# A change to a kernel

A Trainium2 kernel in Tile. Each change is traced through the code before it is run; then its result is given, and at the end why.

## The inputs

From the reference program:

~~~python
D_MODEL = 2048
BATCH = 1
SEQ = 256
DEPTH = 2
N_EVEN = (DEPTH + 1) // 2
N_ODD = DEPTH // 2
SSD_WIDTH = D_MODEL
SSD_HEAD_DIM = 64
SSD_HEADS = SSD_WIDTH // SSD_HEAD_DIM
SSD_GROUPS = 4
SSD_STATE = 128
SSD_CONV = 4
SSD_CHUNK = 256
SSD_CONV_DIM = SSD_WIDTH + 2 * SSD_GROUPS * SSD_STATE
ATT_HEADS = 16
ATT_HEAD_DIM = 128
ATT_WIDTH = ATT_HEADS * ATT_HEAD_DIM
MOBA_BLOCK = 256
MOBA_TOPK = 3
MOBA_Q_CHUNK = 64
ROPE_THETA = 500000.0
ROPE_DIM = ATT_HEAD_DIM // 4
_Z_END = SSD_WIDTH
_XBC_END = _Z_END + SSD_CONV_DIM
_DT_END = _XBC_END + SSD_HEADS
_Q_END = _DT_END + ATT_WIDTH
_K_END = _Q_END + ATT_WIDTH
_V_END = _K_END + ATT_WIDTH
IN0_WIDTH = _V_END + ATT_WIDTH
SPLITS0 = (_Z_END, _XBC_END, _DT_END, _Q_END, _K_END, _V_END)
MIX0_WIDTH = SSD_WIDTH + ATT_WIDTH
S5_WIDTH = D_MODEL
S5_GROUP = 16
S5_GROUPS = S5_WIDTH // S5_GROUP
S5_STATE = 64
S5_SCAN_CHUNK = 128
S5_C_STD = 0.5
DEEPNORM_ALPHA = (2 * DEPTH) ** 0.25
DEEPNORM_BETA = (8 * DEPTH) ** -0.25
~~~

The reference program's inputs, by name, type and shape:

~~~text
x: float32 [1, 256, 2048]
in0_w: float32 [1, 2048, 13344]
conv_w: float32 [1, 4, 3072]
conv_b: float32 [1, 3072]
dt_bias: float32 [1, 32]
a_log: float32 [1, 32]
ssd_d: float32 [1, 32]
ssd_norm_g: float32 [1, 2048]
out0_w: float32 [1, 4096, 2048]
in1_w: float32 [1, 2048, 4096]
s5_lam_re: float32 [1, 128, 64]
s5_lam_im: float32 [1, 128, 64]
s5_log_dt: float32 [1, 128]
s5_b_re: float32 [1, 128, 64, 16]
s5_b_im: float32 [1, 128, 64, 16]
s5_c_re: float32 [1, 128, 16, 64]
s5_c_im: float32 [1, 128, 16, 64]
s5_d: float32 [1, 2048]
glu_w: float32 [1, 2048, 4096]
out1_w: float32 [1, 2048, 2048]
ln_g: float32 [2, 2048]
ln_b: float32 [2, 2048]
~~~

## The kernel

This version passes the check below. Parts that the changes do not touch are left out, as marked.

~~~python
import math
from collections import deque
from contextlib import ExitStack
import numpy as np
import concourse.bass as bass
from concourse import mybir
F32 = mybir.dt.float32
F32R = mybir.dt.float32r
AF = mybir.ActivationFunctionType
OP = mybir.AluOpType
PSUM = bass.MemoryType.PSUM
DRAM = bass.MemoryType.DRAM
P = 128
S = 256
D = 2048
KT = D // P
UK = 2
CU = KT // UK
ALPHA = 4.0 ** 0.25
NKEEP = 6
WARM0 = 70
WARM1 = 60
EPS = 1e-5
NEG = -1e30
SCALE = 128.0 ** -0.5
MAGIC = 12582912.0
# ... lines 27 to 29 left out
PI_LIM = 3.1415925
SLOT = np.array([[8 * (q // 4) + 4 * (q % 2) + 2 * ((q // 2 % 2) ^ h) + q // 2 % 2 for q in range(64)] for h in range(2)])
GORDER = [16 * h + p + 8 * i for h in range(8) for p in range(8) for i in range(2)]
class Pair(list):
    def __init__(self, both, parts):
        super().__init__(parts)
        self.both = both
CONST = {}
PARAM = {}
def _fields(table, spec):
    at = 0
    for name, n in spec:
        table[name] = (at, at + n)
        at += n
    return at
NCONST = _fields(CONST, [("ident", 128), ("causal", 256), ("tril", 128), ("shift", 384),
                         ("kmask", 16), ("sgn", 2), ("rope", 256), ("sel", 32)])
NPARAM = _fields(PARAM, [("convw", 96), ("convb", 24), ("normg", 16), ("ln0g", 16), ("ln0b", 16),
                         ("ssdd", 32), ("dtb", 1), ("alog", 1), ("s5d", 64)])
def _constants():
    c = np.zeros((P, NCONST), np.float32)
    def put(name, a):
        lo, hi = CONST[name]
        c[: a.shape[0], lo:hi] = a.reshape(a.shape[0], -1)
# ... lines 54 to 73 left out
    put("sel", np.tile(np.eye(32, dtype=np.float32), (2, 1)))
    return c
def _chunk(w):
    k, n = w.shape
    return w.reshape(k // (UK * P), UK, P, n // 512, 512).transpose(3, 0, 2, 1, 4).reshape(-1, P, UK * 512)
# ... lines 79 to 108 left out
    def put(name, m):
        lo, hi = PARAM[name]
        pr[: m.shape[0], lo:hi] = m.reshape(m.shape[0], -1)
# ... lines 112 to 120 left out
    def two(m):
        m = np.broadcast_to(m, (128, 64))[GORDER]
        dup = np.concatenate([m.T, m.T], 0)
        pair = m[SLOT].transpose(0, 2, 1).reshape(P, 64)
        return np.concatenate([dup, pair, pair], 1)
# ... lines 126 to 138 left out
def trunk(tc, io, out):
    nc = tc.nc
    V, A, G, T = nc.vector, nc.scalar, nc.gpsimd, nc.tensor
    count = [0]
    def nm(s):
        count[0] += 1
        return f"{s}_{count[0]}"
    with ExitStack() as top:
        enter = top.enter_context
        cst = enter(tc.tile_pool(name="cst", bufs=1))
        slot = enter(tc.tile_pool(name="slot", bufs=1))
        st = enter(tc.tile_pool(name="st", bufs=4))
        main = enter(tc.tile_pool(name="main", bufs=1, space=PSUM))
        dram = enter(tc.tile_pool(name="dram", bufs=1, space=DRAM))
        ct = cst.tile([P, NCONST], F32, name="consts")
        pt = cst.tile([P, NPARAM], F32, name="params")
        def C(name):
            lo, hi = CONST[name]
            return ct[:, lo:hi]
        def PR(name):
            lo, hi = PARAM[name]
            return pt[:, lo:hi]
        ident = C("ident")
        def aux():
            return auxp.tile([P, 512], F32, tag="aux", name=nm("aux"))
        def big(tag, shape, dt=F32):
            return slot.tile(shape, dt, tag=tag, name=nm(tag))
        units = []
        for name in ("wi0", "wo0", "wi1", "wglu", "wo1"):
            units += [io[name][i] for i in range(io[name].shape[0])]
        ready = {}
        nsplit = [0]
        early = {}
        last = {}
        keep = [None, range(0)]
        def split_to(i):
            while nsplit[0] <= min(i, len(units) - 1):
                n = nsplit[0]
                if n in early:
                    early.pop(n)()
                raw = st.tile([P, UK, 512], F32, tag="raw", name=nm("raw"))
                if n == 0:
                    wh = st.tile([P, UK, 512], F32R, tag="wh", name=nm("wh"))
                    wl = st.tile([P, UK, 512], F32R, tag="wl", name=nm("wl"))
                    for k in range(UK):
                        xpart(k)
                        nc.sync.dma_start(raw[:, k, :], units[n][:, k * 512 : k * 512 + 512])
                        A.activation(wh[:, k, :], raw[:, k, :], AF.Copy)
                        V.tensor_tensor(wl[:, k, :], raw[:, k, :], wh[:, k, :].bitcast(F32), op=OP.subtract)
                    ready[n] = (wh, wl)
                    nsplit[0] += 1
                    continue
                nc.sync.dma_start(raw.rearrange("p k n -> p (k n)"), units[n])
                pool, th, tl = (keep[0], f"wh{n % 8}", f"wl{n % 8}") if n in keep[1] else (st, "wh", "wl")
                wh = pool.tile([P, UK, 512], F32R, tag=th, name=nm("wh"))
                last["a"] = A.activation(wh, raw, AF.Copy)
                wl = pool.tile([P, UK, 512], F32R, tag=tl, name=nm("wl"))
                last["v"] = V.tensor_tensor(wl, raw, wh.bitcast(F32), op=OP.subtract)
                ready[n] = (wh, wl)
                nsplit[0] += 1
        jobs = deque()
        back = deque()
        goal = [0, 0.0]
        unit = [0]
        turnno = [0]
        def pump(left):
            n = -(-len(jobs) // max(left, 1))
            for _ in range(n):
                jobs.popleft()()
            if back:
                goal[1] += len(back) / max(goal[0] - unit[0], 1)
            while back and goal[1] >= 1.0:
                back.popleft()()
                goal[1] -= 1.0
        def drain():
            while jobs:
                jobs.popleft()()
        def finish():
            while back:
                back.popleft()()
            goal[1] = 0.0
        def banks():
            turnno[0] += 1
            both = main.tile([P, 2, 512], F32, tag=f"m{turnno[0] % 2}", name=nm("main"))
            return Pair(both, [both[:, o, :] for o in range(2)])
        def xmm(ps, o, wpair, j, hk, start, stop):
            (xh, xl), k = hk
            wh, wl = wpair
            sl = slice(o * P, o * P + P)
            for i, (l, r) in enumerate(((xh, wh), (xh, wl), (xl, wh))):
                T.matmul(ps[o], l[:, k, sl], r[:, j, :], start=start and i == 0, stop=stop and i == 2)
        def wmm(ps, u, nu, hl, wpair):
            pv = [p.rearrange("p (f n) -> p f n", n=S) for p in ps]
            wh, wl = wpair
            steps = [(j, o) for j in range(UK) for o in range(4)]
            if u == nu - 1:
                steps = [(j, o) for o in range(4) for j in range(UK)]
            for j, o in steps:
                first, end = u == 0 and j == 0, u == nu - 1 and j == UK - 1
                (xh, xl), k = hl(u * UK + j)
                sl = slice(o * P, o * P + P)
                for i, (l, r) in enumerate(((wh, xh), (wh, xl), (wl, xh))):
                    T.matmul(pv[o // 2][:, o % 2, :], l[:, j, sl], r[:, k, :],
                             start=first and i == 0 and o % 2 == 0, stop=end and i == 2 and o % 2 == 1,
                             skip_group_check=True)
        def product(kind, hl, nu=CU, prelude=None):
            ps = banks()
            for u in range(nu):
                if prelude:
                    prelude(u)
                split_to(unit[0] + 3)
                wpair = ready.pop(unit[0])
                if kind == "w":
                    wmm(ps, u, nu, hl, wpair)
                else:
                    last = u == nu - 1
                    steps = [(j, o) for o in range(2) for j in range(UK)] if last else [(j, o) for j in range(UK) for o in range(2)]
                    for j, o in steps:
                        xmm(ps, o, wpair, j, hl(u * UK + j), u == 0 and j == 0, last and j == UK - 1)
                unit[0] += 1
                pump(nu - 1 - u)
            return ps
        def product_pair(hl, between, after):
            pss = [banks(), banks()]
            for lo, hi in ((0, CU - 2), (CU - 2, CU)):
                for n, ps in enumerate(pss):
                    for u in range(lo, hi):
                        split_to(unit[0] + 3)
                        wpair = ready.pop(unit[0])
                        for j in range(UK):
                            for o in range(2):
                                xmm(ps, o, wpair, j, hl(u * UK + j), u == 0 and j == 0, u == CU - 1 and j == UK - 1)
                        unit[0] += 1
                        pump(hi - 1 - u)
                    if hi == CU:
# ... lines 274 to 276 left out
        def product_apart(hl, nu, nk, after):
            ps = banks()
            for u in range(nu - nk):
                split_to(unit[0] + 3 + u)
                wpair = ready.pop(unit[0])
                for j in range(UK):
                    for o in range(2):
                        xmm(ps, o, wpair, j, hl(u * UK + j), u == 0 and j == 0, False)
                unit[0] += 1
                pump(nu - nk - 1 - u)
            drain()
            base = unit[0]
            for o in range(2):
                for i in range(nk):
# ... lines 291 to 298 left out
            for i in range(nk):
                ready.pop(base + i)
            unit[0] += nk
        def transpose4(dst, srcs):
            for i, s in enumerate(srcs):
                T.transpose(dst[:, i * P : i * P + P], s, ident)
        idle = cst.tile([P, 64], F32R, name="idle")
        G.memset(idle.bitcast(F32), 0.0)
        def warm(n):
            px = aux()
            for i in range(n):
                T.matmul(px[:64, 0:64], idle, idle, start=i == 0, stop=i == n - 1)
        xh = big("A", [P, KT, S], F32R)
        xl = big("B", [P, KT, S], F32R)
        wb = [dram.tile([P, 1792], F32, name=f"wb{b}") for b in range(16)]
        rho = cst.tile([P, 64], F32, name="rho")
        mr0 = cst.tile([P, 2, 4], F32, name="mr0")
        mr1 = cst.tile([P, 2, 4], F32, name="mr1")
        st0 = cst.tile([P, 2, 4, 6], F32, name="st0")
        st1 = cst.tile([P, 2, 4, 6], F32, name="st1")
        ax = enter(ExitStack())
        auxp = ax.enter_context(tc.tile_pool(name="auxp", bufs=4, space=PSUM))
        with ExitStack() as l0:
            wk = l0.enter_context(tc.tile_pool(name="wk", bufs=1))
            pp = l0.enter_context(tc.tile_pool(name="pp", bufs=1))
            def a4(shape, dt=F32):
                return wk.tile(shape, dt, tag="a4", bufs=6, name=nm("a4"))
            def b3(shape):
                return wk.tile(shape, F32, tag="b3", bufs=4, name=nm("b3"))
            def c2(shape):
                return wk.tile(shape, F32, tag="c2", bufs=3, name=nm("c2"))
            def xpiece(i):
                def go():
                    xr = a4([P, UK, S])
                    nc.sync.dma_start(xr, io["xt"][:, UK * i : UK * i + UK, :])
                    ks = slice(UK * i, UK * i + UK)
                    A.activation(xh[:, ks, :], xr, AF.Copy)
                    V.tensor_tensor(xl[:, ks, :], xr, xh[:, ks, :].bitcast(F32), op=OP.subtract)
                    if i == 5:
                        nc.sync.dma_start(ct, io["consts"])
                        nc.sync.dma_start(pt, io["params"])
                return go
            for i in range(1, CU):
                early[i] = xpiece(i)
            def xpart(k):
                xr = a4([P, S])
                nc.sync.dma_start(xr, io["xt"][:, k, :])
                A.activation(xh[:, k, :], xr, AF.Copy)
                V.tensor_tensor(xl[:, k, :], xr, xh[:, k, :].bitcast(F32), op=OP.subtract)
            warm(WARM0)
            def xhl(k):
                return (xh, xl), k
            hdt = {}
            def dt_mm():
                wdt = a4([P, KT, 32])
                nc.sync.dma_start(wdt, io["wdt"])
                wdp = wk.tile([P, KT, 64], F32R, tag="a4", bufs=6, name="wdp")
                A.activation(wdp[:, :, 0:32], wdt, AF.Copy)
                V.tensor_tensor(wdp[:, :, 32:64], wdt, wdp[:, :, 0:32].bitcast(F32), op=OP.subtract)
                pdt = hdt["p"] = aux()[:64, :S]
                for k in range(KT):
                    T.matmul(pdt, wdp[:, k, :], xh[:, k, :], start=k == 0, stop=False, skip_group_check=True)
                    T.matmul(pdt[:32], wdp[:, k, 0:32], xl[:, k, :], start=False, stop=k == KT - 1, skip_group_check=True)
            cumhl = wk.tile([P, S], F32R, name="cumhl")
            sel = cst.tile([P, 32], F32R, name="sel")
            G.memset(cumhl[64:128, :].bitcast(F32), 0.0)
            dts = wk.tile([P, 2, 32], F32, name="dts")
            cums = wk.tile([P, 2, 32], F32, name="cums")
            def dt_jobs():
                h = {}
                def soft1():
                    A.activation(sel, C("sel"), AF.Copy)
                    dw = wk.tile([32, 4, S], F32, tag="a4", bufs=6, name="dw")
                    ew = wk.tile([32, 4, S], F32, tag="a4", bufs=6, name="ew")
                    h["d"] = [dw[:, i, :] for i in range(4)]
                    h["e"] = [ew[:, i, :] for i in range(4)]
                    sx, na, e, r = h["d"]
                    A.activation(na, hdt["p"][32:64, :], AF.Copy)
                    V.scalar_tensor_tensor(sx, hdt["p"][0:32, :], PR("dtb")[:32, :], na, op0=OP.add, op1=OP.add)
                    V.scalar_tensor_tensor(na, sx, -1.0, sx, op0=OP.mult, op1=OP.min)
                    A.activation(e, na, AF.Exp)
                    V.tensor_scalar(r, e, 2.0, None, op0=OP.add)
                    V.reciprocal(r, r)
                def soft2():
                    sx, na, e, r = h["d"]
                    u, w2, pl, dtv = h["e"]
                    G.tensor_tensor(u, e, r, op=OP.mult)
                    G.tensor_tensor(w2, u, u, op=OP.mult)
                    G.tensor_scalar(pl, w2, 1.0 / 17, None, op0=OP.mult)
                    for k in range(7, 4, -1):
                        G.tensor_scalar(pl, pl, 1.0 / (2 * k + 1), None, op0=OP.add)
                        G.tensor_tensor(pl, pl, w2, op=OP.mult)
                def soft3():
                    u, w2, pl, dtv = h["e"]
                    for k in range(4, -1, -1):
                        G.tensor_scalar(pl, pl, 1.0 / (2 * k + 1), None, op0=OP.add)
                        G.tensor_tensor(pl, pl, w2 if k else u, op=OP.mult)
                def soft4():
                    sx, na, e, r = h["d"]
                    u, w2, pl, dtv = h["e"]
                    V.tensor_scalar(sx, sx, 0.0, None, op0=OP.max)
                    V.scalar_tensor_tensor(dtv, pl, 2.0, sx, op0=OP.mult, op1=OP.add)
                    ea = wk.tile([32, 1], F32, name="ea")
                    A.activation(ea, PR("alog")[:32, :], AF.Exp)
                    V.tensor_scalar(na, dtv, ea, -1.0, op0=OP.mult, op1=OP.mult)
                    V.memset(e, 1.0)
                    V.tensor_tensor_scan(r, e, na, 0.0, op0=OP.mult, op1=OP.add)
                    A.activation(cumhl[0:32, :], r, AF.Copy)
                    V.tensor_tensor(cumhl[32:64, :], r, cumhl[0:32, :].bitcast(F32), op=OP.subtract)
                def turn():
                    sx, na, e, r = h["d"]
                    u, w2, pl, dtv = h["e"]
                    px = aux()
                    for t in range(2):
                        T.transpose(px[:, t * 32 : t * 32 + 32], dtv[:, t * P : t * P + P], ident[:32, :32])
                        T.transpose(px[:, 64 + t * 32 : 96 + t * 32], r[:, t * P : t * P + P], ident[:32, :32])
                    A.activation(dts.rearrange("p t h -> p (t h)"), px[:, 0:64], AF.Copy)
                    A.activation(cums.rearrange("p t h -> p (t h)"), px[:, 64:128], AF.Copy)
                return [soft1, soft2, soft3, soft4, turn]
            cw = PR("convw").rearrange("p (f k) -> p f k", k=4)
# ... lines 419 to 421 left out
                def tap(f):
                    def go():
                        src = ps[f // 2][:, (f % 2) * S : (f % 2) * S + S]
                        A.activation(acc[:, f, :], src, AF.Identity, bias=cb[:, ft + f : ft + f + 1], scale=cw[:, ft + f, 3:4])
                        for k in (2, 1, 0):
                            sh = 3 - k
                            V.scalar_tensor_tensor(acc[:, f, sh:], src[:, : S - sh], cw[:, ft + f, k : k + 1], acc[:, f, sh:],
                                                   op0=OP.mult, op1=OP.add)
                    return go
# ... lines 431 to 444 left out
            def cb_job(g):
                def go():
                    px = aux()
                    T.matmul(px[:, 0:256], bT[:, g, 0:P], cT[:, g, :], start=True, stop=True)
                    T.matmul(px[:, 256:384], bT[:, g, P:S], cT[:, g, P:S], start=True, stop=True)
                    V.tensor_tensor(cbm[:, g, 0:128], px[:, 0:128], C("tril"), op=OP.mult)
                    A.activation(cbm[:, g, 128:256], px[:, 128:256], AF.Copy)
                    V.tensor_tensor(cbm[:, g, 256:384], px[:, 256:384], C("tril"), op=OP.mult)
                return go
# ... lines 454 to 458 left out
            lam = pp.tile([P, 2, 128, 3], F32, name="lam")
            lap = pp.tile([P, 2, 64, 4], F32, name="lap")
            wri = pp.tile([P, 2, 128], F32, name="wri")
            phi = pp.tile([P, 2, 64], F32, name="phi")
            sgn = C("sgn")[:, 0:1]
            nsg = C("sgn")[:, 1:2]
            def trig_job():
# ... lines 466 to 475 left out
                V.tensor_scalar(kk, th, 1.0 / (2 * math.pi), MAGIC, op0=OP.mult, op1=OP.add)
                V.tensor_scalar(kk, kk, MAGIC, None, op0=OP.subtract)
                for cc in (PI_C1, PI_C2, PI_C3):
                    V.scalar_tensor_tensor(th, kk, -cc, th, op0=OP.mult, op1=OP.add)
                V.tensor_scalar(th, th, PI_LIM, -PI_LIM, op0=OP.min, op1=OP.max)
                A.activation(sn, th, AF.Sin)
                A.activation(sh, th, AF.Sin, scale=0.5)
# ... lines 483 to 490 left out
            def table_job():
# ... lines 492 to 495 left out
                V.tensor_tensor(em, em, co, op=OP.mult)
                V.tensor_tensor(em, em, sh, op=OP.subtract)
                li = sh
                V.tensor_tensor(li, ex, sn, op=OP.mult)
# ... lines 500 to 510 left out
                V.tensor_tensor(th, em, im, op=OP.mult)
                V.tensor_tensor(wi, wi, th, op=OP.subtract)
                V.scalar_tensor_tensor(wi, wi, sgn, t0, op0=OP.mult, op1=OP.mult)
                V.tensor_copy(lam[:, 0, :, 0], lr)
# ... lines 515 to 549 left out
            def block_jobs(b):
                h = {}
                gs = slice(8 * b, 8 * b + 8)
                def bars():
                    bc = h["bc"] = pp.tile([P, 4, 8, 16], F32, tag="bc", name=nm("bc"))
                    nc.sync.dma_start(bc.rearrange("p a g m -> p (a g m)"), io["s5bc"][b].rearrange("p a g m -> p (a g m)"))
                    bb = h["bb"] = pp.tile([P, 3, 8, 16], F32, tag="bb", name=nm("bb"))
                    tm = pp.tile([P, 512], F32, tag="tm", name=nm("tm"))
# ... lines 558 to 567 left out
                def lk(i, k):
                    return lam[:, i, gs, k - 1].unsqueeze(2).to_broadcast([P, 8, 16])
                def fk(i):
                    return lap[:, i, 4 * b : 4 * b + 4, :].unsqueeze(2).to_broadcast([P, 4, 16, 4])
                def efs():
                    bc, bb = h["bc"], h["bb"]
                    et = h["et"] = pp.tile([P, 8, 16, 4], F32, tag="et", name=nm("et"))
                    tm = pp.tile([P, 8, 16, 4], F32, tag="tm", name=nm("tm"))
                    ob = h["ob"] = pp.tile([P, 1024], F32, tag="ob", bufs=2, name=nm("ob"))
# ... lines 577 to 582 left out
                    for r in range(2):
                        fv = ob[:, 512 + 256 * r : 768 + 256 * r].rearrange("p (g m t) -> p g m t", g=4, m=16)
                        tm = pp.tile([P, 4, 16, 4], F32, tag="tm", name=nm("tm"))
# ... lines 586 to 588 left out
                def pes():
# ... lines 590 to 600 left out
                    if b % 2 == 0:
                        ktp[0] = pp.tile([P, 8, 16], F32, tag="kt", name=nm("kt"))
# ... lines 603 to 607 left out
                def mts():
                    kf = ktp[0].rearrange("p a m -> p (a m)")
                    pm = aux()
                    om = pp.tile([P, 512], F32, tag="om", name=nm("om"))
                    for j in range(3):
                        T.matmul(pm[:, j * 128 : j * 128 + 128], C("shift")[:, j * P : j * P + P], kf, start=True, stop=True)
                    mv = om.rearrange("p (k t) -> p t k", t=4)
                    V.tensor_copy(mv[:, 3, :], kf)
                    for j in range(3):
                        A.activation(mv[:, 2 - j, :], pm[:, j * 128 : j * 128 + 128], AF.Copy)
                    for i in range(2):
                        nc.gpsimd.dma_start(wb[b - 1 + i][:, 1024:1280], om[:, 256 * i : 256 * i + 256])
# ... lines 620 to 623 left out
            def xs_jobs(ps, j):
                xT = a4([P, 4, S])
                conv_jobs(ps, 8 + 4 * j, xT)
                def back(t):
                    def go():
                        px = aux()
                        transpose4(px, [xT[:, f, t * P : t * P + P] for f in range(4)])
                        A.activation(xs[:, t, 512 * j : 512 * j + 512], px, AF.Copy)
                    return go
                while held:
                    jobs.append(held.popleft())
                held.extend([back(0), back(1)])
# ... lines 636 to 640 left out
            ssq = wk.tile([P, S], F32, name="ssq")
            ones = wk.tile([P, P], F32, name="ones")
# ... lines 643 to 648 left out
                def bcast():
                    d["px"] = aux()
                    for i, h in heads:
                        T.matmul(d["px"][:, i * 256 : i * 256 + 256], sel[:, h : h + 1].to_broadcast([P, P]), cumhl, start=True, stop=True)
                def decay():
                    df = d["df"] = b3([P, 2, 384])
                    for i, h in heads:
                        pc = d["px"][:, i * 256 : i * 256 + 256]
                        A.activation(df[:, i, 0:256], pc, AF.Relu, bias=cums[:, 0, h : h + 1], scale=-1.0)
                        A.activation(df[:, i, 256:384], pc[:, 128:256], AF.Relu, bias=cums[:, 1, h : h + 1], scale=-1.0)
                    A.activation(df, df, AF.Exp, scale=-1.0)
                def weigh():
                    df = d["df"]
                    for i, h in heads:
                        V.scalar_tensor_tensor(df[:, i, 0:256], df[:, i, 0:256], dts[:, 0, h : h + 1], cbm[:, g, 0:256],
                                               op0=OP.mult, op1=OP.mult)
                        V.scalar_tensor_tensor(df[:, i, 256:384], df[:, i, 256:384], dts[:, 1, h : h + 1], cbm[:, g, 256:384],
                                               op0=OP.mult, op1=OP.mult)
                        dg = df[:, i, :].rearrange("p (b n) -> p b n", b=3)[:, 0:3:2, :]
                        V.scalar_tensor_tensor(dg, ident.unsqueeze(1).to_broadcast([P, 2, P]), PR("ssdd")[:, h : h + 1], dg,
                                               op0=OP.mult, op1=OP.add)
                def apply():
                    if k % 2 == 0:
                        pairy[0] = aux()
                    y = d["y"] = pairy[0]
                    df = d["df"]
                    yp = y[:, (k % 2) * S : (k % 2) * S + S]
                    for i, h in heads:
                        xc = slice(64 * h, 64 * h + 64)
                        yo = yp[64 * i : 64 * i + 64, :]
                        T.matmul(yo, xs[:, 0, xc], df[:, i, 0:256], start=True, stop=False)
                        T.matmul(yo[:, 128:256], xs[:, 1, xc], df[:, i, 256:384], start=False, stop=True)
                def comb():
                    if k % 2 == 1:
                        sv = sz[:, k - 1 : k + 1, :].rearrange("p f n -> p (f n)")
                        V.tensor_tensor(sv, d["y"], sv, op=OP.mult)
                        jk = c2([P, 2, S])
                        A.activation(jk.rearrange("p f n -> p (f n)"), sv, AF.Square)
                        for f in range(2):
                            G.tensor_tensor(ssq, ssq, jk[:, f, :], op=OP.add)
                return [bcast, decay, weigh, apply, comb]
            pairy = [None]
            def skewed(lists):
                n = max(len(x) for x in lists)
                out = []
                for t in range(len(lists) + n - 1):
                    fs = [lists[t - s][s] for s in range(n - 1, -1, -1) if 0 <= t - s < len(lists) and s < len(lists[t - s])]
                    out.append(lambda fs=fs: [f() for f in fs])
                return out
            def rms_job():
                px = aux()[:, 0:S]
                T.matmul(px, ones, ssq, start=True, stop=True)
                V.tensor_scalar(ssq, px, 1.0 / D, EPS, op0=OP.mult, op1=OP.add)
                A.activation(ssq, ssq, AF.Sqrt)
                V.reciprocal(ssq, ssq)
            def scale_job(f):
                def go():
                    for ft in (f, f + 1):
                        V.scalar_tensor_tensor(sz[:, ft, :], sz[:, ft, :], PR("normg")[:, ft : ft + 1], ssq, op0=OP.mult, op1=OP.mult)
                return go
# ... lines 709 to 720 left out
            def rope_jobs(ps, dst):
                def rot(i):
                    def go():
                        pv = ps[i].rearrange("p (f n) -> p f n", n=S)
                        q = dst[:, 2 * i : 2 * i + 2, :]
                        tm = b3([64, 2, S])
                        A.activation(q[64:128], pv[64:128], AF.Copy)
                        V.tensor_tensor(q[0:64], pv[0:64], cosb, op=OP.mult)
                        V.tensor_tensor(tm[0:32], pv[32:64], sinb[32:64], op=OP.mult)
                        V.tensor_tensor(tm[32:64], pv[0:32], sinb[0:32], op=OP.mult)
                        G.tensor_tensor(q[0:64], q[0:64], tm, op=OP.add)
                    return go
                jobs.extend([rot(0), rot(1)])
            def attn_jobs(g, qT, kT, v, sg):
                for hp in range(2):
                    hold = {}
                    def score(i, hp=hp, hold=hold):
                        def go():
                            h = 2 * hp + i
                            if i == 0:
                                hold["sn"] = b3([P, 2, 384])
                                hold["mx"] = wk.tile([P, 4], F32, tag="mx", bufs=2, name=nm("mx"))
                                hold["sm"] = wk.tile([P, 4], F32, tag="sm", bufs=2, name=nm("sm"))
# ... lines 744 to 748 left out
                            V.tensor_tensor_reduce(out=sn[:, i, 0:128], in0=px[:, 0:128], in1=C("causal")[:, 128:256], scale=-SCALE,
                                                   scalar=-NEG, op0=OP.add, op1=OP.min, accum_out=m0)
                            V.tensor_tensor_reduce(out=sn[:, i, 128:384], in0=px[:, 128:384], in1=C("causal"), scale=-SCALE,
                                                   scalar=-NEG, op0=OP.add, op1=OP.min, accum_out=m1)
                            A.activation(sn[:, i, 0:128], sn[:, i, 0:128], AF.Exp, scale=-1.0, bias=m0, accum_out=sm[:, 2 * i : 2 * i + 1])
                            A.activation(sn[:, i, 128:384], sn[:, i, 128:384], AF.Exp, scale=-1.0, bias=m1,
                                         accum_out=sm[:, 2 * i + 1 : 2 * i + 2])
                        return go
                    def turn(i, hp=hp, hold=hold):
                        def go():
                            sn = hold["sn"]
                            if i == 0:
                                hold["pT"] = b3([P, 2, 384])
                            sm = hold["sm"][:, 2 * i : 2 * i + 2]
                            V.reciprocal(sm, sm)
                            V.tensor_scalar(sn[:, i, 0:128], sn[:, i, 0:128], sm[:, 0:1], None, op0=OP.mult)
                            V.tensor_scalar(sn[:, i, 128:384], sn[:, i, 128:384], sm[:, 1:2], None, op0=OP.mult)
                            px = aux()
                            transpose4(px, [sn[:, i, n * P : n * P + P] for n in range(3)])
                            A.activation(hold["pT"][:, i, :], px[:, 0:384], AF.Copy)
                        return go
                    def pv(hp=hp, hold=hold):
# ... lines 771 to 784 left out
                        V.tensor_tensor(sv, px.rearrange("p (i n) -> p i n", i=2), sv, op=OP.mult)
                        A.activation(ybh[:, f : f + 2, :], sv, AF.Copy)
                        V.tensor_tensor(ybl[:, f : f + 2, :], sv, ybh[:, f : f + 2, :].bitcast(F32), op=OP.subtract)
                    jobs.extend([score(0), score(1), turn(0), turn(1), pv])
            for g in range(4):
# ... lines 790 to 796 left out
                v = a4([P, 2, 512])
                jobs.extend([lambda ps=ps, v=v, t=t: A.activation(v[:, t, :], ps[t], AF.Copy) for t in range(2)])
                if g == 0:
                    finish()
                    back.append(rms_job)
                    back.extend([scale_job(2 * f) for f in range(8)])
                    for b in range(16):
                        back.extend(block_jobs(b))
                    goal[0] = unit[0] + 13 * CU + 6 * CU
                ps = product("w", xhl)
                sg = a4([P, 4, S])
# ... lines 808 to 812 left out
            def ya_job(i):
                def go():
                    fs = slice(4 * i, 4 * i + 4)
                    A.activation(yah[:, fs, :], sz[:, fs, :], AF.Copy)
                    V.tensor_tensor(yal[:, fs, :], sz[:, fs, :], yah[:, fs, :].bitcast(F32), op=OP.subtract)
                return go
            for i in range(4):
                jobs.insert(3 * i, ya_job(i))
            def mixhl(k):
                if k < 12:
                    return (yb["h"], yb["l"]), k
                if k < 28:
                    return (yah, yal), k - 12
                return (yb["h"], yb["l"]), k - 16
            def tailhl(k):
                return ((yb["h"], yb["l"]), k) if k < 16 else ((yah, yal), k - 16)
            x1 = {}
            def res0(xr, ps, j, ts):
                t0, t1 = ts[0], ts[-1] + 1
                nc.sync.dma_start(xr[:, t0:t1, :], io["xn"][j][:, t0:t1, :])
                for t in ts:
                    dst = x1[0][:, t, 512 * j : 512 * j + 512]
                    V.scalar_tensor_tensor(dst, xr[:, t, :], ALPHA, ps[t], op0=OP.mult, op1=OP.add)
                    V.bn_stats(st0[:, t, j, :], dst)
# ... lines 837 to 845 left out
        def lnrow(i):
            return io["lnr"][i : i + 1, :].to_broadcast([P, D])
        def norm_stats(stt, mr, t):
            V.bn_aggr(mr[:, t, 0:2], stt[:, t, :, :].rearrange("p a b -> p (a b)"))
            V.tensor_scalar(mr[:, t, 2:3], mr[:, t, 1:2], EPS, None, op0=OP.add)
            A.activation(mr[:, t, 2:3], mr[:, t, 2:3], AF.Sqrt)
            return lambda: V.reciprocal(mr[:, t, 2:3], mr[:, t, 2:3])
        with ExitStack() as lt:
            tp = lt.enter_context(tc.tile_pool(name="tp", bufs=1))
            keep[0], keep[1] = tp, range(unit[0] + 2 * CU - NKEEP, unit[0] + 2 * CU)
            rows = [tp.tile([P, D], F32, name=f"row{i}") for i in range(2)]
            for i in range(2):
                nc.sync.dma_start(rows[i], lnrow(i))
            jobs.append(lambda ps=ps: res0(tp.tile([P, 2, 512], F32, tag="xr", name="xr2"), ps, 2, (0, 1)))
# ... lines 860 to 862 left out
            def step(t, i, stats=None):
# ... lines 864 to 867 left out
                xv = x1n[:, t, sl]
                with ExitStack() as pin:
                    if tail:
                        pin.enter_context(tc.issue_after(tail["v"].ins))
                    V.scalar_tensor_tensor(xv, xv, mr0[:, t, 0:1], rows[0][:, sl], op0=OP.subtract, op1=OP.mult)
                    if stats:
                        stats()
# ... lines 875 to 878 left out
                pv = px.rearrange("p (f c s) -> p f s c", f=4, s=4)
                fs = slice(4 * i, 4 * i + 4)
                hv = x1t["h"][:, fs, :].rearrange("p f (s c) -> p f s c", s=4)[:, :, :, 32 * t : 32 * t + 32]
                lv = x1t["l"][:, fs, :].rearrange("p f (s c) -> p f s c", s=4)[:, :, :, 32 * t : 32 * t + 32]
                A.activation(hv, pv, AF.Copy)
                low = V.tensor_tensor(lv, pv, hv.bitcast(F32), op=OP.subtract)
                if (t, i) in ((0, 1), (1, 0)):
                    tail["v"] = low
            def after0(ps, t):
                def first():
                    with ExitStack() as pin:
                        if tail:
                            pin.enter_context(tc.issue_after(tail["v"].ins))
                        res0(tp.tile([P, 2, 512], F32, tag="xr", name=nm("xr")), ps, 3, (t,))
                    step(t, 0, norm_stats(st0, mr0, t))
                jobs.append(first)
                if t == 0:
                    jobs.append(lambda: step(0, 1))
# ... lines 897 to 900 left out
            def x1hl(k):
                return (x1t["h"], x1t["l"]), k
# ... lines 903 to 905 left out
        with ExitStack() as l1:
            wk = l1.enter_context(tc.tile_pool(name="wk1", bufs=2))
            sp = l1.enter_context(tc.tile_pool(name="sp", bufs=1, space=PSUM))
            def w1(tag, shape, bufs=2, dt=F32):
                return wk.tile(shape, dt, tag=tag, bufs=bufs, name=nm(tag))
            ud = [dram.tile([32, 64, 64], F32, name=f"ud{j}") for j in range(4)]
            yd = [dram.tile([32, 64, 64], F32, name=f"yd{j}") for j in range(4)]
            y5 = {}
            def u_store(ps, j):
                ut = w1("ut", [P, 4, S], 1)
                for i in range(2):
                    A.activation(ut[:, 2 * i : 2 * i + 2, :].rearrange("p f n -> p (f n)"), ps[i], AF.Copy)
                nc.gpsimd.dma_start(ud[j].rearrange("g a c -> (g a c)").rearrange("(f p t) -> p f t", p=P, t=S), ut)
            um = {}
            def u_load(hh):
                j, h = hh // 2, hh % 2
                u = um[hh] = w1("um", [P, 12, 64], 3)
                for i in range(2):
                    src = ud[j][16 * h + 8 * i : 16 * h + 8 * i + 8].rearrange("q a c -> a q c")
                    at = 64 * (1 - i)
                    nc.gpsimd.dma_start(u[64 * i : 64 * i + 64, 0:8, :], src)
                    nc.gpsimd.dma_start(u[at : at + 64, 8:12, :], src[:, 1::2, :])
            steps = {}
            def at(t, f):
                steps.setdefault(t, []).append(f)
            ysd = {}
            def ssm(b):
# ... lines 933 to 935 left out
                def load():
                    wt = d["w"] = w1("wt", [P, 1792], 4)
                    nc.gpsimd.dma_start(wt, wb[b])
                    ph = wt[:, 1280:1792].rearrange("p (a n) -> p a n", a=2)
                    d["cos"] = ph[:, 0, :].unsqueeze(1).to_broadcast([P, 2, 256])
                    d["sin"] = ph[:, 1, :].unsqueeze(1).to_broadcast([P, 2, 256])
                def table():
                    rt = d["rt"] = w1("rt", [P, 4, 64])
                    G.memset(rt[:, :, 0:1], 0.0)
                    G.tensor_copy(rt[:, :, 1:], rho[:, 4 * b : 4 * b + 4].unsqueeze(2).to_broadcast([P, 4, 63]))
                def enc():
                    px = d["x"] = sp.tile([P, 2, 512], F32, tag="enc", name=nm("enc"))
                    wt, u = d["w"], um[b // 2]
                    for q in range(2):
                        for r in range(2):
                            for e, i, at in tiles:
                                a = 2 * q + e
                                T.matmul(px[64 * at : 64 * at + 64, i, r * 128 + q * 64 : r * 128 + q * 64 + 64],
                                         wt[64 * i : 64 * i + 64, a * P + 64 * r : a * P + 64 * r + 64],
                                         u[64 * i : 64 * i + 64, 4 * b2 + a, :], start=True, stop=True)
                def turned(src):
                    p1, p2 = w1("p1", [P, 2, 256]), w1("p2", [P, 2, 256])
                    for p, t in ((p1, d["cos"]), (p2, d["sin"])):
                        if src is None:
                            t4 = t.rearrange("p r (i n) -> p r i n", i=2)
                            sv = d["x"][:, :, 0:256].rearrange("p i (r n) -> p r i n", r=2)
                            V.tensor_tensor(p.rearrange("p r (i n) -> p r i n", i=2), sv, t4, op=OP.mult)
                        else:
                            V.tensor_tensor(p, src, t, op=OP.mult)
                    return p1, p2
                def rec1():
                    p1, p2 = turned(None)
                    V.tensor_tensor(p1[:, 0], p1[:, 0], p2[:, 1], op=OP.add)
                    V.tensor_tensor(p1[:, 1], p1[:, 1], p2[:, 0], op=OP.subtract)
                    d["p"] = p1
                def rec2():
                    rt = d["rt"].rearrange("p a c -> p (a c)")
                    gt = d["g"] = w1("gt", [P, 2, 256])
                    for r in range(2):
                        V.tensor_tensor_scan(gt[:, r, :], rt, d["p"][:, r, :], 0.0, op0=OP.mult, op1=OP.add)
                    p1, p2 = turned(gt)
                    V.tensor_tensor(gt[:, 0], p1[:, 0], p2[:, 1], op=OP.subtract)
                    V.scalar_tensor_tensor(gt[:, 1], p1[:, 1], -1.0, p2[:, 0], op0=OP.mult, op1=OP.subtract)
                def dec():
                    wt, u, gt = d["w"], um[b // 2], d["g"]
                    py = d["y"] = sp.tile([P, 2, 512], F32, tag="dec", name=nm("dec"))
# ... lines 982 to 989 left out
                                    T.matmul(o, wt[rows, 1024 + 64 * a : 1088 + 64 * a], rhs, start=True, stop=False)
                                else:
                                    k = 512 + 256 * (part - 1) + 64 * (2 * i + q)
                                    n = 64 * (2 * i + q)
                                    T.matmul(o[:, 1:64], wt[rows, k : k + 64], gt[rows, part - 1, n : n + 63], start=False, stop=part == 2)
                def act():
                    if b2 == 0:
                        ysd[0] = w1("ys", [P, 2, 4, 64], 1)
                    ys = ysd[0]
                    A.activation(ys[:, :, 2 * b2 : 2 * b2 + 2, :], d["y"][:, :, 0:128].rearrange("p i (q c) -> p i q c", c=64),
                                 AF.Gelu_apprx_tanh)
                    if b2 == 1:
                        dst = yd[j][16 * h : 16 * h + 16].rearrange("(i q e) a c -> e a i q c", i=2, e=2)
                        for i in range(2):
                            nc.gpsimd.dma_start(dst[0, :, i], ys[0:64, i])
                            nc.gpsimd.dma_start(dst[1, :, 1 - i], ys[64:128, i])
                t = 2 * b
                at(t + 4, act)
                at(t + 3, dec)
                at(t + 2, rec2)
                at(t + 1, rec1)
                at(t, enc)
                at(t - 1, table)
                at(t - 2, load)
            def y_load(j):
                y5[j] = w1("ut", [P, 4, S], 1)
                nc.gpsimd.dma_start(y5[j], yd[j].rearrange("g a c -> (g a c)").rearrange("(f p t) -> p f t", p=P, t=S))
            def y_split(j):
                if j == 0:
                    y5["h"] = big("A", [P, KT, S], F32R)
                    y5["l"] = big("B", [P, KT, S], F32R)
                yt = y5[j]
                fs = slice(4 * j, 4 * j + 4)
                with tc.issue_after(last["a"].ins), tc.issue_after(last["v"].ins):
                    A.activation(y5["h"][:, fs, :], yt, AF.Copy)
                    V.tensor_tensor(y5["l"][:, fs, :], yt, y5["h"][:, fs, :].bitcast(F32), op=OP.subtract)
            for b in range(16):
                ssm(b)
                if b % 2 == 0:
                    at(2 * b - 2, lambda b=b: u_load(b // 2))
                if b % 4 == 3:
                    at(2 * b + 6, lambda b=b: y_load(b // 4))
                    at(2 * b + 8, lambda b=b: y_split(b // 4))
            sg1 = wk.tile([P, 2, D], F32, tag="sg1", bufs=1, name="sg1")
            for j in range(8):
                ps = product("w" if j < 4 else "x", x1hl) if j else first1
                if j < 4:
                    jobs.append(lambda ps=ps, j=j: u_store(ps, j))
                else:
                    jobs.append(lambda ps=ps, j=j: A.activation(sg1[:, :, 512 * j - 2048 : 512 * j - 1536], ps.both, AF.Silu))
                if j == 0:
                    back.extend([lambda fs=fs: [f() for f in fs] for t, fs in sorted(steps.items())])
                    goal[0] = unit[0] + 7*CU+10
            def y5hl(k):
                return (y5["h"], y5["l"]), k
            y2h = big("C", [P, KT, S], F32R)
            y2l = big("F", [P, KT, S], F32R)
            def glu_jobs(ps, j):
                d = {}
                def gate():
                    sb = w1("gt", [P, 2, 256])
                    A.activation(sb, ps.both[:, :, 256:512], AF.Sigmoid)
                    t1 = d["t"] = w1("p1", [P, 2, 256])
                    V.tensor_tensor(t1, ps.both[:, :, 0:256], sb, op=OP.mult)
                    V.tensor_tensor(t1, t1, sg1[:, :, 256 * j : 256 * j + 256], op=OP.mult)
                def turn():
                    px = sp.tile([P, 2, 512], F32, tag=("enc", "dec")[j % 2], name=nm("turn"))[:, 0, :]
                    transpose4(px, [d["t"][:, o, f * P : f * P + P] for f in range(2) for o in range(2)])
                    pv = px.rearrange("p (f s c) -> p f s c", f=2, s=4)
                    ho, lo = (y[:, 2 * j : 2 * j + 2, :].rearrange("p f (c s) -> p f s c", s=4) for y in (y2h, y2l))
                    A.activation(ho, pv, AF.Copy)
                    V.tensor_tensor(lo, pv, ho.bitcast(F32), op=OP.subtract)
                rest = lambda: None
                jobs.extend([gate, rest, rest, turn])
            def y2hl(k):
                return (y2h, y2l), k
# ... lines 1066 to 1070 left out
        with ExitStack() as l2:
            tp = l2.enter_context(tc.tile_pool(name="tp2", bufs=1))
            keep[0], keep[1] = tp, range(unit[0] + 2 * CU, unit[0] + 3 * CU)
            gb1 = big("A", [P, 2, D])
            nc.gpsimd.dma_start(gb1[:, 0, :], lnrow(2))
            nc.gpsimd.dma_start(gb1[:, 1, :], lnrow(3))
            def res1(ps, j, t):
                dst = x1[:, t, 512 * j : 512 * j + 512]
                V.scalar_tensor_tensor(dst, dst, ALPHA, ps[t], op0=OP.mult, op1=OP.add)
                V.bn_stats(st1[:, t, j, :], dst)
            for j in range(3):
                ps = product("x", y2hl, prelude=lambda u: split_to(unit[0] + 3 + u) if j == 2 else None) if j else first2
                for t in range(2):
                    jobs.append(lambda ps=ps, j=j, t=t: res1(ps, j, t))
            def after1(ps, t):
                def first():
                    res1(ps, 3, t)
                    norm_stats(st1, mr1, t)()
                    V.scalar_tensor_tensor(mr1[:, t, 3:4], mr1[:, t, 0:1], -1.0, mr1[:, t, 2:3], op0=OP.mult, op1=OP.mult)
                def piece(i):
                    def go():
                        sl = slice(576 * i, min(576 * i + 576, D))
                        xv = x1[:, t, sl]
                        if i == 3:
                            A.activation(xv, xv, AF.Identity, bias=mr1[:, t, 3:4], scale=mr1[:, t, 2:3])
                            G.tensor_tensor(xv, xv, gb1[:, 0, sl], op=OP.mult)
                            G.tensor_tensor(xv, xv, gb1[:, 1, sl], op=OP.add)
                        else:
                            V.scalar_tensor_tensor(xv, xv, mr1[:, t, 0:1], gb1[:, 0, sl], op0=OP.subtract, op1=OP.mult)
                            V.scalar_tensor_tensor(xv, xv, mr1[:, t, 2:3], gb1[:, 1, sl], op0=OP.mult, op1=OP.add)
                        (nc.sync if i % 2 else nc.scalar).dma_start(out[t * P : t * P + P, sl], xv)
# ... lines 1102 to 1106 left out
def kernel(**inputs):
    import concourse.bacc as _bacc
    import concourse.tile as _tile
    from concourse.bass_utils import run_bass_kernel_spmd as _run
    nc = _bacc.Bacc("TRN2", target_bir_lowering=False, num_devices=1)
    arrays, io = {}, {}
    for name, a in _layout(inputs).items():
        arrays[f"in_{name}"] = np.ascontiguousarray(a)
        io[name] = nc.dram_tensor(f"in_{name}", a.shape, mybir.dt.from_np(a.dtype), kind="ExternalInput").ap()
    out = nc.dram_tensor("out_x", (S, D), F32, kind="ExternalOutput").ap()
    with _tile.TileContext(nc, schedule_with_timeline_sim=True) as tc:
        trunk(tc, io, out)
    r = _run(nc, [arrays], core_ids=[0])
    return r.results[0]["out_x"].reshape(1, S, D)
~~~

## The check

Each version is built for the chip and then run in the instruction-level simulator with its race detector on. The run must end, and the outputs must be finite and agree with the reference within bounds. A version can fail by a data race, a semaphore race, a deadlock, NaN or inf, wrong values, a read of memory that it has not written, or a refusal by the build. The simulator fills memory that was never written with NaN and refuses most reads of bytes that still belong to an earlier tile. Tile gives a tile its slot at its first write; tiles of one tag take their slots in the order in which the code first writes them, while other ready work may be reordered; a deadlock over slots is found when the kernel is built. The race detector takes semaphore waits and drains, with what follows from them, as order. Queue order serves between TensorE's matmuls and transposes, except in the row-tile case below; on another engine it does not order a compute instruction's write after an earlier compute instruction's read, whatever the distance. It also counts as data races, when nothing orders them, two engines on one PSUM bank and 32-partition quadrant, reads included; two matmuls from different row tiles of one tiling mode into one bank and quadrant; and two Pool instructions in which different Q7 cores both read or both write the same 16 partitions, the cores being counted from each operand's start partition. A wait on an engine's compute instruction covers its earlier compute instructions. Most reads of SBUF or PSUM bytes last written under another tensor's name are refused, padding included.

## Change 1, to the kernel above

~~~diff
--- before.py
+++ after.py
@@ -201,21 +201,26 @@
         goal = [0, 0.0]
         unit = [0]
         turnno = [0]
+        def run(job):
+            with ExitStack() as pin:
+                for ins in last.values():
+                    pin.enter_context(tc.issue_after(ins.ins))
+                job()
         def pump(left):
             n = -(-len(jobs) // max(left, 1))
             for _ in range(n):
-                jobs.popleft()()
+                run(jobs.popleft())
             if back:
                 goal[1] += len(back) / max(goal[0] - unit[0], 1)
             while back and goal[1] >= 1.0:
-                back.popleft()()
+                run(back.popleft())
                 goal[1] -= 1.0
         def drain():
             while jobs:
-                jobs.popleft()()
+                run(jobs.popleft())
         def finish():
             while back:
-                back.popleft()()
+                run(back.popleft())
             goal[1] = 0.0
         def banks():
             turnno[0] += 1
@@ -1020,9 +1025,8 @@
                     y5["l"] = big("B", [P, KT, S], F32R)
                 yt = y5[j]
                 fs = slice(4 * j, 4 * j + 4)
-                with tc.issue_after(last["a"].ins), tc.issue_after(last["v"].ins):
-                    A.activation(y5["h"][:, fs, :], yt, AF.Copy)
-                    V.tensor_tensor(y5["l"][:, fs, :], yt, y5["h"][:, fs, :].bitcast(F32), op=OP.subtract)
+                A.activation(y5["h"][:, fs, :], yt, AF.Copy)
+                V.tensor_tensor(y5["l"][:, fs, :], yt, y5["h"][:, fs, :].bitcast(F32), op=OP.subtract)
             for b in range(16):
                 ssm(b)
                 if b % 2 == 0:
~~~

### Trace

1. The hunks in order.
 - Hunk 1 adds `run(job)`. It opens `tc.issue_after(ins.ins)` for every value of `last`, then calls the job.
 - Hunk 1 also routes `pump` (both queues), `drain` and `finish` through `run`.
 - Hunk 2 removes the two `issue_after` contexts around the ACT copy and the Vector subtract in `y_split`.
 - No shape, tag, PSUM bank or index expression changes. What changes is scheduling edges on ScalarE and VectorE.

2. Is `last` in `run` the right object? `product` assigns `last = u == nu - 1`, but that name is local to `product`. `run` is defined in `trunk` beside `last = {}`, so it sees the dictionary. `split_to` fills it with `last["a"]` and `last["v"]` for every unit but unit 0. On the first trip, `split_to(unit[0] + 3)` has already split units 1 to 3 before the first `pump`, so both keys exist. This closes at `last["a"] = A.activation(wh, raw, AF.Copy)`.

3. Does nesting hold where a job carries its own pin? `step` and `first` enter `tc.issue_after(tail["v"].ins)` inside the new context. The removed lines nested two such contexts already, on two engines. An inner pin adds an edge and removes none. All edges point to instructions traced earlier, so edges alone make no cycle. A cycle needs an earlier-traced instruction that waits on a later-traced one, and a slot wait can be exactly that.

4. Do ordinary products make such a slot wait? `wh` and `wl` in `st` have `bufs=4`. At trip u, `split_to(unit[0] + 3)` leaves units u, u+1, u+2 and u+3 split and unconsumed, which is four. The split of u+3 needs the slot of u-1, whose matmuls were traced in the previous trip. Those matmuls depend only on work traced before. First trip of a product: units 0 to 3. Middle trip u=4: units 4 to 7. Last trip u=7: units 7 to 10, the last three belonging to the next product. A job pinned behind unit 10's split therefore waits for matmuls of unit 6. The matmuls of unit 6 of this product do not need the output of the jobs in that pump. No cycle here.

5. The same question for `product_apart`, which calls `split_to(unit[0] + 3 + u)` while `unit[0] += 1` also runs, so the lead grows by two per trip. Its call is left out. The printed range `keep[1] = range(unit[0] + 2 * CU - NKEEP, unit[0] + 2 * CU)` sets the numbers: 16 units per product with the last 6 kept, so `nu` is 16 and `nk` is 6, and the loop has 10 trips. Call the first unit B.
 - u=0 splits to B+3.
 - u=3 splits to B+9.
 - u=6 splits to B+15.
 - u=9 splits to B+9+3+9 = B+21.
 
 Units B+10 to B+15 go to `tp` under their own tags. Units B+16 to B+21 are not in the range, so they take `st` slots. They are the first six units of the next product, `wi1`.

6. Who frees the slots of those six? The `st` tiles of tag `wh` are written in the order B+6, B+7, B+8, B+9, B+16, B+17, B+18, B+19, B+20, B+21. Four slots exist. B+16 to B+19 take the slots of B+6 to B+9, whose matmuls are in this loop. B+20 needs the release of one of the four held by B+16 to B+19, and B+21 needs another. Those are released only by the matmuls of the `wi1` product, traced after `product_apart`. So in the passing code the activations for B+20 and B+21 simply sit waiting while other ready work goes ahead of them. At the end of trip u=9, `last["a"]` and `last["v"]` are the ones of B+21.

7. What do the matmuls of B+16 onward need? The first `wi1` product uses `x1hl`, which returns `(x1t["h"], x1t["l"])`. In `wmm` unit 0 reads `r[:, k, :]` for k=0 and 1, all 256 tokens. Those bytes are written in `step(0, 0)` and its t=1 counterpart: `A.activation(hv, pv, AF.Copy)` and `low = V.tensor_tensor(lv, pv, ...)`, with `fs = slice(4 * i, 4 * i + 4)` at i=0.

8. How is `step` traced? `after0` appends `first`, and `first` calls `step(t, 0, norm_stats(...))`. `after0` is the per-half callback of the last `wo0` product, and t=0 cannot be evacuated before the kept units finish that half. That is after the ten-trip loop and its `drain()`. Hence `first` leaves `jobs` through `pump` or `drain`, and now through `run`, with `last` at B+21 or a later unit. Neither can be earlier, since `nsplit` only grows.

9. Closing the loop:
 - the ScalarE copy into `hv` carries an edge behind the split activation of B+21 or later;
 - that activation waits for a `wh` slot held by a unit among B+16 to B+19;
 - that slot is freed by the matmuls of that unit;
 - those matmuls read `x1t["h"]`, which the copy into `hv` writes.
 
 The Vector side makes the same ring through `wl` and `lv`. `res0` inside `first`, on Vector, is also held, so even the residual for t=0 is stuck. The old code had no pin from `step` to `last`; its only pin was `tail["v"]`, an instruction of an earlier step.

10. Could a reorder dissolve it? The edge is fixed at trace time and the four slots are all occupied by tiles whose readers need `x1t`. No schedule offers another slot, since `st` has `bufs=4` and B+16 onward lie outside `keep[1]`. The left-out call lines could change it only by passing other sizes than the printed `keep` range requires.

11. Remaining places, briefly. In layer 2, `keep` covers `range(unit[0] + 2 * CU, unit[0] + 3 * CU)`, a full product in `tp2`, so splits ahead need no `st` slot there. The pins removed from `y_split` return through `run`, because `y_split` runs from `back`. DMA starts on the sync and gpsimd queues are on neither pinned engine, so they get no edge. None of this matters for the ring in step 9.

12. Weighing. No unordered access or unwritten read is added; edges are only added. The one fault is a cycle between slot release and the new issue edges at the layer boundary, met on every schedule and found while the kernel is built. The forecast is a deadlock over the `wh`/`wl` slots.

Verdict before the run: it deadlocks (chance of passing: 5 in 100).

### Result

The version deadlocked.

~~~text
DeadlockException: Deadlock detected!
Tile xr_1260_9729 (needed by I-9730, InstDMACopy from kernel.py::837) is waiting for a slot of tag 'xr' of pool 'tp' (bufs=1); all of that tag's slots are held by xr_1254_9604.
Tile wh_1249_9546 (needed by I-9547, InstActivation from kernel.py::194) is waiting for a slot of tag 'wh' of pool 'st' (bufs=4); all of that tag's slots are held by wh_1237_9498, wh_1240_9504, wh_1243_9522, wh_1246_9528.
Tile raw_1274_9924 (needed by I-9925, InstDMACopy from kernel.py::191) is waiting for a slot of tag 'raw' of pool 'st' (bufs=4); all of that tag's slots are held by raw_1248_9544, raw_1251_9550, raw_1266_9846, raw_1269_9876.
If the tiles on a line above must be live at the same time, raise bufs= for their tag or give some of them another tag.
  line 1121, in kernel: with _tile.TileContext(nc, schedule_with_timeline_sim=True) as tc:
~~~

## Trying a fix

Step 9 found this ring. By allocation order, wh_1249 is B+20; its holders wh_1237, wh_1240, wh_1243 and wh_1246 are B+16 to B+19. xr_1254 and xr_1260 likely belong to the two `first` jobs. The pin must name a split needing only slots freed by traced matmuls.

~~~diff
--- before.py
+++ after.py
@@ -171,4 +171,5 @@
         early = {}
         last = {}
+        marks = {}
         keep = [None, range(0)]
         def split_to(i):
@@ -195,4 +196,5 @@
                 wl = pool.tile([P, UK, 512], F32R, tag=tl, name=nm("wl"))
                 last["v"] = V.tensor_tensor(wl, raw, wh.bitcast(F32), op=OP.subtract)
+                marks[n] = (last["a"], last["v"])
                 ready[n] = (wh, wl)
                 nsplit[0] += 1
@@ -204,5 +206,5 @@
         def run(job):
             with ExitStack() as pin:
-                for ins in last.values():
+                for ins in marks.get(min(unit[0] + 2, nsplit[0] - 1), ()):
                     pin.enter_context(tc.issue_after(ins.ins))
                 job()
~~~

After an ordinary trip, `unit[0] + 2` is the newest split, so those pins stay. At B+10 it names kept unit B+12, and at B+16 it names B+18, whose slot comes from B+8. B+20 becomes a target only after the matmuls of B+16 are traced. No tile or space is added. The remaining risk is another slot ring in a left-out job list, which the first deadlock could have hidden. Chance of passing: 82 in 100.

The patched version passed the check.

The run confirms that the capped pin builds and that no second fault was hidden; it was not run on a chip. It does not test the reading of the `xr` tiles, a guess through the left-out `after0` call. The patch cures the fault. It gives up the pins behind splits beyond `unit[0] + 2`, also in the layer 2 prelude, where `tp2` holds the tiles of the last product only and the j=2 product's own units still take `st` slots. No other printed place needs mending.

## Why change 1 failed

The deciding rule comes from the code and the message: a pinned job must not stand behind a split whose slot frees only through that job's output. Before the change, only `y_split` was pinned to `last`, and it runs during ordinary products, where the newest split's slot comes from matmuls already traced; `step` was pinned only to `tail["v"]`, a Vector instruction of an earlier step.

On a chip. The build stops while the instructions are being ordered, so no program exists and nothing reaches a chip.

The trace in hindsight. Steps 5 to 9 decided it. Step 5 holds a false statement: it says "the lead grows by two per trip", but the lead is 3+u and grows by one; the split target grows by two, as the trace's own B+3, B+9, B+15 and B+21 show. Step 11 is wrong that the splits ahead in layer 2 need no `st` slot. If U is the first unit of the j=2 product, trip u=2 splits up to U+7, which lies outside `keep[1]` and takes the `st` slot of U+3, whose matmuls are traced only in trip 3. That makes no ring, because the two `res1` jobs left from j=1 are traced in trips 0 and 1, so no job is pinned in trip 2. The product sizes 16 and 6 were inferred from `keep[1]`, the call being left out; the message does not state them but agrees with them. Step 8 rested partly on the left-out `after0` call, and the order of the tile names in the message fits it. Step 9 puts the ring through the `hv` copy, and its remark that `res0` is held as well fits the message. The patched version passed with only the target of the pin changed, which bears out that the reach of the pin, and not the routing through `run`, was the fault.

To carry over. When a change pins jobs behind the most recently traced instruction, find the place where prefetch runs furthest ahead, and check whether that instruction's slot can free without the pinned job's own output.
